# Feed-forward start-up: queue for the gated-activation stores, and the order of the Strassen operand preparation around the first direct products

A Trainium2 kernel in Tile, reviewed for correctness before it was run.

## The reference

~~~python
import jax, jax.numpy as jnp
from jax import lax
import numpy as np
D_MODEL = 1024
BATCH = 1
SEQ = 1024
DEPTH = 1
CHUNK = 64
N_META = 16
HEAD_DIM = 64
Q_BLOCK = 128
POOL_WINDOWS = (2, 4, 8, 16)
N_POOL_GROUPS = 4
POOL_WIDTH = D_MODEL // 4
POOL_GROUP = POOL_WIDTH // N_POOL_GROUPS
FOX_HEADS = (3 * D_MODEL // 8) // HEAD_DIM
FOX_WIDTH = FOX_HEADS * HEAD_DIM
SB_HEADS = (3 * D_MODEL // 8) // HEAD_DIM
SB_WIDTH = SB_HEADS * HEAD_DIM
MIX_WIDTH = POOL_WIDTH + FOX_WIDTH + SB_WIDTH
IN_WIDTH = POOL_WIDTH + 3 * FOX_WIDTH + FOX_HEADS + 3 * SB_WIDTH
IN_SPLITS = (
    POOL_WIDTH,
    POOL_WIDTH + FOX_WIDTH,
    POOL_WIDTH + 2 * FOX_WIDTH,
    POOL_WIDTH + 3 * FOX_WIDTH,
    POOL_WIDTH + 3 * FOX_WIDTH + FOX_HEADS,
    POOL_WIDTH + 3 * FOX_WIDTH + FOX_HEADS + SB_WIDTH,
    POOL_WIDTH + 3 * FOX_WIDTH + FOX_HEADS + 2 * SB_WIDTH,
)
D_FF = ((8 * D_MODEL // 3 + 255) // 256) * 256
EPS = 1e-6
kernel_name = 'hymba_pool_fox_stickbreak_trunk'
def rmsnorm(x, g):
    x32 = x.astype(jnp.float32)
    y = x32 * lax.rsqrt(jnp.mean(x32 * x32, axis=-1, keepdims=True) + EPS)
    return (y * g.astype(jnp.float32)).astype(x.dtype)
def head_rmsnorm(y, gain, n_heads):
    b, l, _ = y.shape
    y32 = y.reshape(b, l, n_heads, HEAD_DIM).astype(jnp.float32)
    y32 = y32 * lax.rsqrt(jnp.mean(y32 * y32, axis=-1, keepdims=True) + EPS)
    return (y32.reshape(b, l, n_heads * HEAD_DIM) * gain.astype(jnp.float32)).astype(y.dtype)
def split_heads(t, n_heads):
    b, l, _ = t.shape
    return t.reshape(b, l, n_heads, HEAD_DIM).transpose(0, 2, 1, 3)
def query_blocks(t):
    l = t.shape[2]
    t = t.reshape(t.shape[:2] + (l // Q_BLOCK, Q_BLOCK) + t.shape[3:])
    return jnp.moveaxis(t, 2, 0)
def merge_blocks(o):
    nblk, b, h, q, d = o.shape
    o = jnp.moveaxis(o, 0, 2).reshape(b, h, nblk * q, d)
    return o.transpose(0, 2, 1, 3).reshape(b, nblk * q, h * d)
def multiscale_pool_mixer(u, pool_w, pool_scale):
    b, l, _ = u.shape
    ug = u.reshape(b, l, N_POOL_GROUPS, POOL_GROUP).astype(jnp.float32)
    cs = jnp.cumsum(ug, axis=1)
    cs0 = jnp.concatenate([jnp.zeros_like(cs[:, :1]), cs], axis=1)
    t1 = jnp.arange(1, l + 1)[:, None]
    win = jnp.array(POOL_WINDOWS, dtype=jnp.int32)[None, :]
    lo = jnp.maximum(t1 - win, 0)
    window_sum = cs - cs0[:, lo, jnp.arange(N_POOL_GROUPS)[None, :]]
    mean = window_sum / (t1 - lo).astype(jnp.float32)[None, :, :, None]
    d = (mean - ug).astype(u.dtype)
    mixed = jnp.einsum('blgc,gcd->blgd', d, pool_w)
    return mixed.reshape(b, l, POOL_WIDTH) * pool_scale
def forgetting_attention(q, k, v, log_f):
    c = jnp.cumsum(log_f.astype(jnp.float32), axis=1).transpose(0, 2, 1)
    l = q.shape[2]
    pos = jnp.arange(l)
    k32 = k.astype(jnp.float32)
    scale = HEAD_DIM ** -0.5
    def block(args):
        qb, cb, tq = args
        s = jnp.einsum('bhqd,bhkd->bhqk', qb.astype(jnp.float32), k32) * scale
        s = s + cb[..., None] - c[:, :, None, :]
        s = jnp.where(pos[None, :] <= tq[:, None], s, -jnp.inf)
        p = jax.nn.softmax(s, axis=-1)
        return jnp.einsum('bhqk,bhkd->bhqd', p.astype(v.dtype), v)
    o = lax.map(block, (query_blocks(q), query_blocks(c), pos.reshape(-1, Q_BLOCK)))
    return merge_blocks(o)
def stick_breaking_attention(q, k, v):
    l = q.shape[2]
    pos = jnp.arange(l)
    k32 = k.astype(jnp.float32)
    scale = HEAD_DIM ** -0.5
    def block(args):
        qb, tq = args
        z = jnp.einsum('bhqd,bhkd->bhqk', qb.astype(jnp.float32), k32) * scale
        strict = pos[None, :] < tq[:, None]
        log_beta = jax.nn.log_sigmoid(z)
        log_1m = jnp.where(strict, jax.nn.log_sigmoid(-z), 0.0)
        later = lax.cumsum(log_1m, axis=3, reverse=True) - log_1m
        a = jnp.where(strict, jnp.exp(log_beta + later), 0.0)
        return jnp.einsum('bhqk,bhkd->bhqd', a.astype(v.dtype), v)
    o = lax.map(block, (query_blocks(q), pos.reshape(-1, Q_BLOCK)))
    return merge_blocks(o)
def setup_inputs(seed: int = 0) -> dict:
    key = jax.random.key(seed)
    ks = jax.random.split(key, 15)
    f32 = jnp.float32
    n = jax.random.normal
    return {
        'x': n(ks[0], (BATCH, SEQ, D_MODEL), f32),
        'meta_tokens': n(ks[1], (N_META, D_MODEL), f32),
        'norm1': 1.0 + 0.05 * n(ks[2], (DEPTH, D_MODEL), f32),
        'w_in': n(ks[3], (DEPTH, D_MODEL, IN_WIDTH), f32) * D_MODEL ** -0.5,
        'forget_bias': jax.random.uniform(ks[4], (DEPTH, FOX_HEADS), f32, 1.0, 4.0),
        'pool_w': n(ks[5], (DEPTH, N_POOL_GROUPS, POOL_GROUP, POOL_GROUP), f32) * POOL_GROUP ** -0.5,
        'pool_scale': 1.0 + 0.1 * n(ks[6], (DEPTH, POOL_WIDTH), f32),
        'fox_out_gain': 1.0 + 0.05 * n(ks[7], (DEPTH, FOX_WIDTH), f32),
        'sb_out_gain': 1.0 + 0.05 * n(ks[8], (DEPTH, SB_WIDTH), f32),
        'w_out': n(ks[9], (DEPTH, MIX_WIDTH, D_MODEL), f32) * MIX_WIDTH ** -0.5,
        'norm2': 1.0 + 0.05 * n(ks[10], (DEPTH, D_MODEL), f32),
        'w_gate': n(ks[11], (DEPTH, D_MODEL, D_FF), f32) * D_MODEL ** -0.5,
        'w_up': n(ks[12], (DEPTH, D_MODEL, D_FF), f32) * D_MODEL ** -0.5,
        'w_down': n(ks[13], (DEPTH, D_FF, D_MODEL), f32) * D_FF ** -0.5,
        'final_norm': 1.0 + 0.05 * n(ks[14], (D_MODEL,), f32),
    }
def reference(x, meta_tokens, norm1, w_in, forget_bias, pool_w, pool_scale, fox_out_gain,
              sb_out_gain, w_out, norm2, w_gate, w_up, w_down, final_norm):
    b, s_len, _ = x.shape
    l = N_META + s_len
    l_pad = -(-l // Q_BLOCK) * Q_BLOCK
    meta = jnp.broadcast_to(meta_tokens[None].astype(x.dtype), (b, N_META, D_MODEL))
    h = jnp.concatenate([meta, x, jnp.zeros((b, l_pad - l, D_MODEL), x.dtype)], axis=1)
    for i in range(DEPTH):
        a = rmsnorm(h, norm1[i])
        proj = a @ w_in[i]
        u, qf, kf, vf, fl, qs, ks_, vs = jnp.split(proj, IN_SPLITS, axis=-1)
        y_pool = multiscale_pool_mixer(u, pool_w[i], pool_scale[i])
        log_f = jax.nn.log_sigmoid(fl.astype(jnp.float32) + forget_bias[i].astype(jnp.float32))
        y_fox = forgetting_attention(split_heads(qf, FOX_HEADS), split_heads(kf, FOX_HEADS),
                                     split_heads(vf, FOX_HEADS), log_f)
        y_fox = head_rmsnorm(y_fox, fox_out_gain[i], FOX_HEADS)
        y_sb = stick_breaking_attention(split_heads(qs, SB_HEADS), split_heads(ks_, SB_HEADS),
                                        split_heads(vs, SB_HEADS))
        y_sb = head_rmsnorm(y_sb, sb_out_gain[i], SB_HEADS)
        h = h + jnp.concatenate([y_pool, y_fox, y_sb], axis=-1) @ w_out[i]
        a = rmsnorm(h, norm2[i])
        h = h + (jax.nn.silu(a @ w_gate[i]) * (a @ w_up[i])) @ w_down[i]
    h = rmsnorm(h, final_norm)
    return h[:, N_META:N_META + s_len]
_drawn_inputs = setup_inputs
def setup_inputs(seed=0):
    import zlib
    import numpy as np
    out = dict(_drawn_inputs(seed))
    spreads = {}
    factors = {}
    for name, (base, spread) in spreads.items():
        noise = np.random.default_rng([zlib.crc32(name.encode()), seed]).standard_normal(out[name].shape)
        drawn = base * np.exp(spread * noise) if base else spread * noise
        out[name] = __import__('jax').numpy.asarray(drawn.astype(out[name].dtype))
    for name, factor in factors.items():
        out[name] = (out[name] * factor).astype(out[name].dtype)
    return out
~~~

## The kernel before

This version passed the check below.

Parts that the change does not touch are left out, as marked.

~~~python
from contextlib import ExitStack
import concourse.bass as bass
import concourse.tile as tile
from concourse import mybir
from concourse.masks import make_identity
from concourse._compat import with_exitstack
F32 = mybir.dt.float32
F32R = mybir.dt.float32r
BF16 = mybir.dt.bfloat16
AF = mybir.ActivationFunctionType
ALU = mybir.AluOpType
PSUM = bass.MemoryType.PSUM
D = 1024
KD = 8
NM = 16
SEQ = 1024
L = NM + SEQ
NH = 6
FF = 22
EPS = 1e-6
NB = 9
T0 = 528
KPIECES = ((0, 264), (264, 264), (528, 512))
NEG = -1e30
# ... lines 25 to 44 left out
):
    nc = tc.nc
    V, S, G, PE = nc.vector, nc.scalar, nc.gpsimd, nc.tensor
    def pool(name, side=None, space=None, bufs=1):
# ... lines 49 to 53 left out
        return tc.tile_pool(name=name, bufs=bufs, reuse_waits="tile", **kw)
    uid = [0]
    def T(p, shape, dt, tag, bufs=1):
        uid[0] += 1
        return p.tile(list(shape), dt, tag=tag, bufs=bufs, name=f"{tag}_{uid[0]}")
    PAIRS = [((i >= 3), (2 + i - 3 if i >= 3 else 11 + i), 2 * (i % 3), (2 + i - 3 if i >= 3 else 5 + i))
# ... lines 60 to 76 left out
    MMB, SB_, OB = 2, 4, 2
    WB = 5
# ... lines 79 to 84 left out
    ident = cst.tile([128, 128], F32, name="ident")
    make_identity(nc, ident)
    identb = cst.tile([128, 128], BF16, name="identb")
    V.tensor_copy(identb, ident)
    n1 = cst.tile([128, KD], F32, name="n1")
    nc.scalar.dma_start(n1, norm1)
    n2 = cst.tile([128, KD], F32, name="n2")
    nc.scalar.dma_start(n2, norm2)
    gn = cst.tile([128, 6], F32, name="gn")
    nc.scalar.dma_start(gn, gains)
    psc = cst.tile([128, 2], F32, name="psc")
    nc.scalar.dma_start(psc, pool_scale)
    fb = cst.tile([6, 1], F32, name="fb")
    nc.scalar.dma_start(fb, fbias)
    epst = cst.tile([128, 1], F32, name="epst")
    V.memset(epst, EPS)
    mhalf = cst.tile([128, NB], F32, name="mhalf")
    V.memset(mhalf, -0.5)
    sel = cst.tile([128, NH], F32R, name="sel")
# ... lines 104 to 110 left out
    for strict in range(2):
        m = cst.tile([128, 128], BF16, name=f"cmask{strict}")
# ... lines 113 to 118 left out
    hmean = cst.tile([128, 128], F32R, name="hmean")
# ... lines 120 to 128 left out
    def wpart(c, hf):
        raw = T(r1, [128, 2, 128], F32, "wr", 4)
        nc.sync.dma_start(raw, w_in[c, :, 2 * hf:2 * hf + 2, :])
        wh = T(r1, [128, 2, 128], F32R, "wh", WB)
        hi_pool(wh, raw)
        wl = T(r1, [128, 2, 128], F32R, "wl", WB)
        WPE[0].tensor_tensor(wl, raw, wh, ALU.subtract)
        return wh, wl
    WPE = [V]
    def wflat(parts):
        return [(parts[k // 2][0][:, k % 2, :], parts[k // 2][1][:, k % 2, :]) for k in range(KD)]
    def wload(c):
        return wflat([wpart(c, hf) for hf in range(4)])
# ... lines 142 to 163 left out
    for k in range(KD):
        raws[k] = T(sp_, [128, L], F32, "xr", 4)
        nc.sync.dma_start(raws[k], xT[:, k, :])
        if k % 2 == 0:
            wq = wpart(C0, k // 2)
# ... lines 169 to 174 left out
        for t0, n in ((0, T0), (T0, 512)):
            rw = raws[k][:, t0:t0 + n]
            S.activation(xhi(k, t0, n), rw, AF.Copy, scale=n1[:, k:k + 1])
            V.scalar_tensor_tensor(xlo(k, t0, n), rw, n1[:, k:k + 1], xhi(k, t0, n), ALU.mult, ALU.subtract)
        if k >= 2:
            square(k - 2)
# ... lines 181 to 191 left out
    sql = T(sp_, [128, L], F32R, "sq", 2)
    V.tensor_tensor(sql, acc, sqh, ALU.subtract)
    for i, (t0, n) in enumerate(KPIECES):
        PE.matmul(sums[i][:, :n], ones, sqh[:, t0:t0 + n], start=True, stop=False)
# ... lines 196 to 203 left out
    def forget_weights():
        flr = T(sp_, [128, KD, 6], F32, "flr")
        nc.sync.dma_start(flr, w_fl)
        zero_r(G, wfl)
        fv = flr.rearrange("p a b -> p (a b)")
        V.tensor_copy(wfl[:, 0:48], fv)
        V.tensor_tensor(wfl[:, 64:112], fv, wfl[:, 0:48], ALU.subtract)
        zero_r(G, csum)
    def forget_gates():
# ... lines 213 to 232 left out
        hi_pool(csum[0:6, :], fl)
        G.tensor_tensor(csum[32:38, :], fl, csum[0:6, :], ALU.subtract)
    def proj_piece(w, t0, n, out_):
        p = mm("mm", [128, 512], MMB)
# ... lines 237 to 250 left out
    def queries(pr, j, p):
# ... lines 252 to 254 left out
        for h in range(2):
# ... lines 256 to 259 left out
            S.copy(hi[b:b + 64, :], t[a:a + 64, :])
            (V if first or h else G).tensor_tensor(lo[a:a + 64, :], t[a:a + 64, :], hi[a:a + 64, :], ALU.subtract)
    def keys(pr, t0, n, p):
        t = T(at, [128, 512], F32, "pt", 3)
        V.tensor_tensor(t[:, :n], p[:, :n], rbc[:, t0:t0 + n], ALU.mult)
        for h in range(2):
# ... lines 266 to 270 left out
            hi_pool(dh, src)
            (V if first else G).tensor_tensor(dl, src, dh, ALU.subtract)
    def values(pr, cv):
        w = wload(cv)
# ... lines 275 to 278 left out
        def turn(t, b0, nb):
# ... lines 280 to 285 left out
            for i0, rows, ni in (((0, NM, 1), (1, 128, 2)) if b0 == 0 else ((0, 128, nb),)):
                for h in range(2):
# ... lines 288 to 290 left out
                    S.copy(dh, src)
                    V.tensor_tensor(dl, src, dh, ALU.subtract)
        for t0, n, b0, nb in ((0, NM + 256, 0, 3), (NM + 256, 256, 3, 2), (T0, 512, 5, 4)):
            o = []
# ... lines 295 to 336 left out
    def head_norm(op, gi, yt, last=False):
# ... lines 338 to 342 left out
        sl = T(at, [128, 512], F32R, "nt", 2)
        V.tensor_tensor(sl, sq, sh, ALU.subtract)
        pm = mm("o", [128, 512], OB)
        PE.matmul(pm, hmean, sh, start=True, stop=False)
# ... lines 347 to 368 left out
    FGS = 4
    DEEP = (1, 1, 1, 1, 2, 2, 3, 3)
    SBM, SBR = 6, {0: (0, 1, 3, 4), 4: (), 5: (0, 2, 4)}
    sb_count = [0]
    def sb_scores(pr, h, t, _):
        pr.pt = []
        for ii in range(2):
            nk, pcs = pieces(2 * t + ii)
            if t > 1 or pr is not prs[5]:
                P = T(ap_, [128, L], F32, "P", 4)
            elif ii == 0:
                both = T(ap_, [128, L], F32, "P", 4)
                P = both[:, :NM + 128 * (2 * t + 1)]
            else:
                P = both[:, L - nk:]
            prev = None
            for k0, k1 in reversed(pcs):
# ... lines 386 to 398 left out
                V.tensor_tensor_scan(r[:, ::-1], e[:, ::-1], (e if on_dve else r)[:, ::-1],
                                     0.0 if prev is None else prev[:, 0:1], ALU.add, ALU.max if on_dve else ALU.add)
                V.tensor_tensor(P[:, k0:k1], s, r, ALU.subtract)
                prev = r
            S.activation(P[:, :nk], P[:, :nk], AF.Exp)
# ... lines 404 to 412 left out
    def fox_scores(pr, h, t, cb):
        pr.pt = []
        for ii in range(2):
            nk, pcs = pieces(2 * t + ii)
            P = T(ap_, [128, L], F32, "P", 4)
# ... lines 418 to 430 left out
    def weighted(pr, h, t, ptiles, po):
# ... lines 432 to 441 left out
        S.copy(ph[:, :256], tp[:, :256])
        V.tensor_tensor(pl[:, :256], tp[:, :256], ph[:, :256], ALU.subtract)
        av(0, (ph[:, :256], pl[:, :256]), 0, True)
        kbs = list(range(1, nkb))
        for g in range(0, len(kbs), 2):
# ... lines 447 to 457 left out
            for a, b in rngs:
                S.copy(ph[:, a:b], tpf[:, a:b])
                V.tensor_tensor(pl[:, a:b], tpf[:, a:b], ph[:, a:b], ALU.subtract)
            for gi, kb in enumerate(pair):
                c = 128 if kb == nkb - 1 else 0
                av(kb, (ph[:, 256 * gi + c:256 * gi + 256], pl[:, 256 * gi + c:256 * gi + 256]), c, False)
            yield 0.5
    def attention():
# ... lines 466 to 468 left out
        def back(p, h, t, pts):
# ... lines 470 to 474 left out
            if h == 1 and tt == 0:
# ... lines 476 to 479 left out
                else:
                    yh, yl = [T(at, [128, 512], F32R, "q1", 6) if j else T(x0, [128, T0], F32R, "xb", 8)[:, :512]
                              for _ in range(2)]
                    (hi_pool if j else S.copy)(yh, yo)
                    V.tensor_tensor(yl, yo, yh, ALU.subtract)
                    last_y[j] = (yh, yl)
                    if j == 1:
# ... lines 487 to 510 left out
    def pool_pieces(ci):
# ... lines 512 to 514 left out
        for g in range(2):
            nc.sync.dma_start(pw[64 * g:64 * g + 64, 64 * g:64 * g + 64], pool_w[2 * ci + g])
        pwh = T(ap_, [128, 128], F32R, "pwh")
        S.copy(pwh, pw)
        pwl = T(ap_, [128, 128], F32R, "pwl")
        V.tensor_tensor(pwl, pw, pwh, ALU.subtract)
        late = []
        def mix(s0, n, dh, dl):
# ... lines 523 to 530 left out
        for t0, m in ((0, 264), (248, 280), (512, 272), (768, 272)):
# ... lines 532 to 553 left out
            for g in range(2):
                win = 2 << (2 * ci + g)
                r = slice(64 * g, 64 * g + 64)
                V.scalar_tensor_tensor(dd[r, :n], lv[-2 + g][r, NM:m], 1.0 / win, u[r, NM:m],
                                       ALU.mult, ALU.subtract)
            dh = T(ap_, [128, 512], F32R, "r", 3)
            hi_pool(dh[:, :n], dd[:, :n])
            dl = T(ap_, [128, 512], F32R, "r", 3)
            V.tensor_tensor(dl[:, :n], dd[:, :n], dh[:, :n], ALU.subtract)
            while late:
                mix(*late.pop())
# ... lines 565 to 569 left out
    def split_weights(g, c):
# ... lines 571 to 573 left out
        if g == 0:
            for q in range(4):
                raw = T(r1, [128, 2, 128], F32, "wr", 4).rearrange("p a b -> p (a b)")
                qs = slice(256 * q, 256 * q + 256)
                nc.sync.dma_start(raw, w_out[128 * c:128 * c + 128, qs])
                hi_pool(wh[:, qs], raw)
                G.tensor_tensor(wl[:, qs], raw, wh[:, qs], ALU.subtract)
        else:
            for q in range(2):
                raw = T(regions["wo"], [128, 512], F32, "wor", 2)
                qs = slice(512 * q, 512 * q + 512)
                nc.sync.dma_start(raw, w_out[128 * c:128 * c + 128, qs])
                hi_pool(wh[:, qs], raw)
                G.tensor_tensor(wl[:, qs], raw, wh[:, qs], ALU.subtract)
        return wh, wl
    def split_y(c, j):
        raw = T(x0, [128, T0], F32, "xb", 8)[:, :512] if regions["wo"] is None else T(regions["wo"], [128, 512], F32, "yr", 3)
        nc.sync.dma_start(raw, ysd[c][:, 512 * j:512 * j + 512])
        yh = T(x0, [128, T0], F32R, "xb", 8)[:, :512]
        hi_pool(yh, raw)
        yl = T(x0, [128, T0], F32R, "xb", 8)[:, :512]
        G.tensor_tensor(yl, raw, yh, ALU.subtract)
        return yh, yl
    def out_block(b, tb, yy, ws):
        ts_ = slice(128 * tb, 128 * tb + 128)
        for dh in range(2):
            ds = slice(512 * dh, 512 * dh + 512)
            p = mm("mm", [128, 512], MMB)
            i = 0
            for (yh, yl), (wh, wl) in zip(yy, ws):
                for y_, w_ in ((yh, wh), (yh, wl), (yl, wh)):
                    PE.matmul(p, y_[:, ts_], w_[:, ds], start=i == 0, stop=i == 3 * len(ws) - 1)
                    i += 1
            V.tensor_tensor(h[b][:, ds], p, h[b][:, ds], ALU.add)
            yield 0.65 * len(ws)
    def out_load(g, j):
        if g not in wts:
            wts[g] = [split_weights(g, c) for c in OGROUPS[g]]
        return [last_y[j] if c == PAIRS[5][3] else split_y(c, j) for c in OGROUPS[g]]
    def out_part(g, j, yy=None):
        if yy is None:
            yy = out_load(g, j)
        for tb in range(4):
            yield from out_block(4 * j + tb, tb, yy, wts[g])
    def out_last(j):
        step = out_part(len(OGROUPS) - 1, j, ylast[j])
        for tb in range(4):
            b = 4 * j + tb
            next(step)
            next(step)
            hs = T(x0, [128, D + 32], F32, "xa", 4)[:, :D]
            S.activation(hs, h[b], AF.Square, accum_out=ssq2[:, b:b + 1])
            if j:
                S.activation(r2[:, b:b + 1], ssq2[:, b:b + 1], AF.Ln, scale=1.0 / D, bias=epst[:, 0:1])
                S.activation(r2[:, b:b + 1], r2[:, b:b + 1], AF.Exp, scale=-0.5)
            else:
                G.tensor_scalar(r2[:, b:b + 1], ssq2[:, b:b + 1], 1.0 / D, EPS, ALU.mult, ALU.add)
                G.tensor_tensor(r2[:, b:b + 1], r2[:, b:b + 1], mhalf[:, 0:1], ALU.pow)
            S.activation(hs, h[b], AF.Copy, scale=r2[:, b:b + 1])
            nc.sync.dma_start(hsd[b], h[b])
            hss[b] = hs
            yield 1.3
    def turn_block(b):
        j, tb = b // 4, b % 4
        for g in range(2):
            tp = mm("s", [128, 4, 128], SB_) if j else mm("o", [128, 4, 128], OB)
            for k in range(4):
                PE.transpose(tp[:, k, :], hss[b][:, 128 * (4 * g + k):128 * (4 * g + k) + 128], ident)
            V.tensor_tensor(bf[g, j][:, :, 128 * tb:128 * tb + 128], tp,
                            n2[:, 4 * g:4 * g + 4].unsqueeze(2).to_broadcast([128, 4, 128]), ALU.mult)
    def split_block(b):
        j, ts_ = b // 4, slice(128 * (b % 4), 128 * (b % 4) + 128)
        for g in range(2):
            S.copy(bs[g, j][0][:, :, ts_], bf[g, j][:, :, ts_])
            V.tensor_tensor(bs[g, j][1][:, :, ts_], bf[g, j][:, :, ts_], bs[g, j][0][:, :, ts_], ALU.subtract)
    OGROUPS = ((5, 2), (3, 4), (0, 1), (6, 7))
    wts, bf, bs, hss, last_y = {}, {}, {}, {}, {}
    dpool = ctx.enter_context(tc.tile_pool(name="dp", bufs=1, space=bass.MemoryType.DRAM))
    ysd = {c: dpool.tile([128, SEQ], F32, name=f"ysd{c}") for c in range(8)}
    hsd = [dpool.tile([128, D], F32, name=f"hsd{b}") for b in range(8)]
    gsd = [dpool.tile([128, SEQ], F32, name=f"gsd{c}") for c in range(FF)]
    ssq2 = cst.tile([128, 8], F32, name="ssq2")
    r2 = cst.tile([128, 8], F32, name="r2")
    prs = [Pair() for _ in range(6)]
    class Stream:
        def __init__(self, g, boost=0):
            self.g, self.at, self.on, self.boost = g, 0.0, True, boost
        def step(self):
            try:
                with tc.high_priority(offset=self.boost):
                    c = next(self.g)
                if c is None:
                    return False
                self.at += c
            except StopIteration:
                self.on = False
            return True
        def finish(self):
            while self.on:
                self.step()
    def interleave(a, at_, f, ft):
        f0, a0 = f.at, a.at
        while a.on:
            if f.on and f.at - f0 < ft and (f.at - f0) * at_ <= (a.at - a0) * ft:
                f.step()
            elif not a.step():
                break
        while f.on and f.at - f0 < ft:
            f.step()
    def chain(*gs):
        for g in gs:
            yield from g
    def after(g, n, s):
        for i, c in enumerate(g):
            yield c
            if i == n:
                yield from s
    regions = {"wo": None}
    h = {}
    def open_out():
        first = out_load(0, 1)
        for b in (4, 5, 6, 7, 0, 1, 2, 3):
            h[b] = T(hp, [128, D], F32, "x1", 8)
            nc.sync.dma_start(h[b], xtok[NM + 128 * b:NM + 128 * b + 128, :])
        r1_stack.close()
        wos.enter_context(x0_stack.pop_all())
        regions["wo"] = wos.enter_context(pool("wo", side="right"))
        yield from out_part(0, 1, first)
    wos = ExitStack()
    project_first(prs[0], PAIRS[0][1])
    st_stack.close()
    at_stack = ExitStack()
    ap_ = at_stack.enter_context(pool("ap"))
    def filler():
        for p in range(1, 6):
            gen = project(prs[p], PAIRS[p][1])
            if p == 1:
                gen = after(gen, FGS, forget_gates())
            for ci in range(2):
                if p == POOLS[ci]:
                    yield from pool_pieces(ci)
            yield from gen
        yield from open_out()
        for g, j in ((0, 0), (1, 1), (1, 0), (2, 1), (2, 0)):
            yield from out_part(g, j)
    SBC, FOXC = 65.0, 38.0
    PC, UC = 32.6, 12.0
    AHEAD, X4, X5, X6 = 12.0, 20.0, 43.0, 12.0
    BOOST = 300
    POOLS = (2, 4)
    GOALS = (PC + 8, PC + 4, PC, PC + UC, PC - AHEAD + X4, X5)
    att, f = Stream(attention(), BOOST), Stream(filler())
    goal = AHEAD
    for p in range(6):
        goal += GOALS[p]
        interleave(att, FOXC if PAIRS[p][0] else SBC * (0.7 if p == 5 else 1), f, goal - f.at)
    f.finish()
    g = len(OGROUPS) - 1
    ylast = {1: out_load(g, 1)}
    y6 = split_y(OGROUPS[g][0], 0)
    f = Stream(out_last(1))
    interleave(att, SBC * 0.3, f, X6)
    f.finish()
    ylast[0] = [y6, last_y[0]]
    at_stack.close()
    attn_stack.close()
    wp = ctx.enter_context(pool("wp"))
    e1 = ctx.enter_context(pool("e1"))
    e2_stack = ExitStack()
    e2 = e2_stack.enter_context(pool("e2"))
    HB = [128, 4, 512]
    def split_quarter(a):
        wh = T(wp, [128, 4, 128], F32R, "wh", 8)
        S.copy(wh, a)
        wl = T(wp, [128, 4, 128], F32R, "wl", 8)
        V.tensor_tensor(wl, a, wh, ALU.subtract)
        return wh, wl
    def raw_chunk(src, c, p, tag, bufs):
        raw = T(p, [128, KD, 128], F32, tag, bufs)
        nc.sync.dma_start(raw, src[c])
        return raw[:, 0:4, :], raw[:, 4:8, :]
    def product(p, ws, xs_, first):
        i = 0
        for k in range(4):
            for ww, xx in ((0, 0), (0, 1), (1, 0)):
                PE.matmul(p, ws[ww][:, k, :], xs_[xx][:, k, :], start=first and i == 0, stop=i == 11,
                          skip_group_check=True)
                i += 1
    for _ in range(3):
        T(wp, [128, 512], F32, "sg", 3)
    for g in range(2):
        bf[g, 1] = T(e2, HB, F32, "f", 4)
        bs[g, 1] = [T(e1, HB, F32R, "s", 4) for _ in range(2)]
    for b in range(4, 8):
        turn_block(b)
        split_block(b)
    PAIR0 = (0, 1)
    with tc.high_priority(offset=0):
        dw = {(c, m): [split_quarter(a) for a in raw_chunk((w_gate, w_up)[m], c, wp, "raw", 3)]
              for c in PAIR0 for m in range(2)}
    for _ in out_last(0):
        pass
    for g in range(2):
        bf[g, 0] = T(e2, HB, F32, "f", 4)
    for b in range(4):
        turn_block(b)
    wos.close()
    hp_stack.close()
    rt_stack = ExitStack()
    rt = rt_stack.enter_context(pool("rt", side="right"))
    def parts(p, tag, bufs, a):
        hi, lo = [T(p, HB, F32R, tag, bufs) for _ in range(2)]
        S.copy(hi, a)
        V.tensor_tensor(lo, a, hi, ALU.subtract)
        return hi, lo
    def store(c, j, g):
        nc.scalar.dma_start(gsd[c][:, 512 * j:512 * j + 512], g)
    def direct(c, j):
        gu = []
        for m in range(2):
            p = mm("s", [128, 512], SB_)
            for kh in range(2):
                product(p, dw[c, m][kh], bs[kh, j], kh == 0)
            if m == 0:
                sg = T(wp, [128, 512], F32, "sg", 3)
                S.activation(sg, p, AF.Silu)
            else:
                V.tensor_tensor(sg, sg, p, ALU.mult)
        store(c, j, sg)
    t3f = T(rt, HB, F32, "t", 10)
    G.tensor_tensor(t3f, bf[1, 1], bf[0, 1], ALU.subtract)
    t3 = parts(rt, "t", 10, t3f)
    for g in range(2):
        bs[g, 0] = [T(rt, HB, F32R, "t", 10) for _ in range(2)]
    for b in range(4):
        split_block(b)
    for c in PAIR0:
        direct(c, 1)
    G.tensor_tensor(bf[0, 1], bf[0, 1], bf[0, 0], ALU.subtract)
    t1 = parts(rt, "t", 10, bf[0, 1])
    G.tensor_tensor(bf[1, 1], bf[1, 1], bf[0, 1], ALU.subtract)
    t2 = parts(rt, "t", 10, bf[1, 1])
    G.tensor_tensor(bf[1, 0], bf[1, 0], bf[1, 1], ALU.subtract)
    t4 = parts(e1, "s", 4, bf[1, 0])
    for c in PAIR0:
        direct(c, 0)
    e2_stack.close()
    po_stack = ExitStack()
    po = po_stack.enter_context(pool("po"))
    for _ in range(10):
        T(po, [128, 512], F32, "cg", 10)
    for _ in range(4):
        T(po, [128, 512], F32, "tmp", 4)
    def strassen(src, c0):
        a00, a01 = raw_chunk(src, c0, wp, "raw", 3)
        a10, a11 = raw_chunk(src, c0 + 1, po, "raw", 2)
        def comb(x, y):
            t = T(po, [128, 4, 128], F32, "ss", 3)
            G.tensor_tensor(t, x, y, ALU.subtract)
            return t
        p, r, q = mm("mm", [128, 512], MMB), mm("s", [128, 512], SB_), mm("s", [128, 512], SB_)
        def tmp(x, y):
            t = T(po, [128, 512], F32, "tmp", 4)
            V.tensor_tensor(t, x, y, ALU.add)
            return t
        def result(x, y):
            t = T(po, [128, 512], F32, "cg", 10)
            V.tensor_tensor(t, x, y, ALU.add)
            return t
        w1 = split_quarter(a00)
        s1 = T(po, [128, 4, 128], F32, "ss", 3)
        G.tensor_tensor(s1, a10, a11, ALU.add)
        s2 = comb(s1, a00)
        w6 = split_quarter(s2)
        product(p, w1, bs[0, 0], True)
        u1 = T(po, [128, 512], F32, "tmp", 4)
        S.copy(u1, p)
        product(r, w6, t2, True)
        u2 = tmp(r, u1)
        w5 = split_quarter(s1)
        product(q, w5, t1, True)
        w7 = split_quarter(comb(a00, a10))
        product(r, w7, t3, False)
        u3 = tmp(r, u1)
        c11 = result(q, u3)
        w2 = split_quarter(a01)
        product(p, w2, bs[1, 0], False)
        w4 = split_quarter(a11)
        product(r, w4, t4, False)
        c10 = result(r, u1)
        w3 = split_quarter(comb(a01, s2))
        product(q, w3, bs[1, 1], False)
        c01 = result(q, u2)
        return {(0, 0): p, (1, 0): c10, (0, 1): c01, (1, 1): c11}
    for c0 in range(2, FF, 2):
        gate = strassen(w_gate, c0)
        for key, x in gate.items():
            if key == (0, 0):
                gate[key] = T(po, [128, 512], F32, "cg", 10)
            S.activation(gate[key], x, AF.Silu)
        up = strassen(w_up, c0)
        for key, x in up.items():
            g = gate[key]
            (V if key == (0, 0) else G).tensor_tensor(g, g, x, ALU.mult)
            store(c0 + key[0], key[1], g)
    po_stack.close()
    rt_stack.close()
    dn = ctx.enter_context(pool("dn", side="right"))
    fnb = T(dn, [128, D], F32, "fnb")
    half = T(dn, [128, 2], F32, "half")
    nc.sync.dma_start(fnb, final_norm.to_broadcast([128, D]))
    OUTB = 4
    def hidden(c, j):
        raw = T(wp, [128, 512], F32, "sg", 3)
        nc.sync.dma_start(raw, gsd[c][:, 512 * j:512 * j + 512])
        gh, gl = [T(wp, [128, 512], F32R, t, 8) for t in ("wh", "wl")]
        S.copy(gh, raw)
        V.tensor_tensor(gl, raw, gh, ALU.subtract)
        raw = T(wp, [128, D], F32, "raw", 3)
        nc.sync.dma_start(raw, w_down[128 * c:128 * c + 128, :])
        dw_ = []
        for dh in range(2):
            ds = slice(512 * dh, 512 * dh + 512)
            wh, wl = [T(wp, [128, 512], F32R, t, 8) for t in ("wh", "wl")]
            S.copy(wh, raw[:, ds])
            V.tensor_tensor(wl, raw[:, ds], wh, ALU.subtract)
            dw_.append((wh, wl))
        return (gh, gl), dw_
    def finish(b, ps_):
        hb = T(dn, [128, D], F32, "h", 4)
        nc.sync.dma_start(hb, hsd[b])
        for dh in range(2):
            ds = slice(512 * dh, 512 * dh + 512)
            V.tensor_tensor(hb[:, ds], ps_[dh], hb[:, ds], ALU.add)
            if b == 3:
                sc = T(dn, [128, 512], F32, "fq", OUTB)
                S.activation(sc, hb[:, ds], AF.Square, scale=D ** -0.5, accum_out=half[:, dh:dh + 1])
        rb = r2[:, b:b + 1]
        if b == 3:
            V.tensor_scalar(rb, half[:, 0:1], half[:, 1:2], EPS, ALU.add, ALU.add)
        else:
            sc = T(dn, [128, D], F32, "fq", OUTB)
            S.activation(sc, hb, AF.Square, scale=D ** -0.5, accum_out=ssq2[:, b:b + 1])
            V.tensor_scalar(rb, ssq2[:, b:b + 1], EPS, None, ALU.add)
        G.tensor_tensor(rb, rb, mhalf[:, 0:1], ALU.pow)
        ot = T(dn, [128, D], F32, "fq", OUTB)
        cut = D // 2 if b == 3 else D
        for d0 in range(0, D, cut):
            ds = slice(d0, d0 + cut)
            V.scalar_tensor_tensor(ot[:, ds], hb[:, ds], rb, fnb[:, ds], ALU.mult, ALU.mult)
            (nc.scalar if d0 else nc.sync).dma_start(out[128 * b:128 * b + 128, ds], ot[:, ds])
    for j in (1, 0):
        banks = {}
        for i in range(8):
            tag, bufs = (("s", SB_), ("s", SB_), ("s", SB_), ("s", SB_), ("mm", MMB), ("mm", MMB), ("o", OB), ("o", OB))[i]
            banks[i // 2, i % 2] = mm(tag, [128, 512], bufs)
        def add(c, hid, tb, dh):
            gg, dw_ = hid
            for gi, wi in ((0, 0), (0, 1), (1, 0)):
                PE.matmul(banks[tb, dh], gg[gi][:, 128 * tb:128 * tb + 128], dw_[dh][wi],
                          start=c == 0 and (gi, wi) == (0, 0), stop=c == FF - 1 and gi == 1, skip_group_check=True)
        for c in range(FF - 2):
            hid = hidden(c, j)
            for tb in range(4):
                for dh in range(2):
                    add(c, hid, tb, dh)
        hids = [(c, hidden(c, j)) for c in range(FF - 2, FF)]
        for tb in range(4):
            for dh in range(2):
                for c, hid in hids:
                    add(c, hid, tb, dh)
            finish(4 * j + tb, [banks[tb, 0], banks[tb, 1]])
def kernel(x, meta_tokens, norm1, w_in, forget_bias, pool_w, pool_scale, fox_out_gain, sb_out_gain,
           w_out, norm2, w_gate, w_up, w_down, final_norm):
    import numpy as np
    import concourse.bacc as bacc
    from concourse.bass_utils import run_bass_kernel_spmd
    a = {k: np.asarray(v) for k, v in dict(
        x=x, meta=meta_tokens, n1=norm1, win=w_in, fb=forget_bias, pw=pool_w, psc=pool_scale, fg=fox_out_gain,
        sg=sb_out_gain, wo=w_out, n2=norm2, wg=w_gate, wu=w_up, wd=w_down, fn=final_norm).items()}
    hrow = np.concatenate([a["meta"], a["x"][0]], axis=0)
    win = a["win"][0]
    wmain = np.concatenate([win[:, :1408], win[:, 1414:]], axis=1)
    def tiled(w):
        return w.reshape(KD, 128, -1, 128).transpose(2, 1, 0, 3)
    def cols(v):
        return v.reshape(-1, 128).T
    host = [
        ("xT", hrow.T.reshape(KD, 128, L).transpose(1, 0, 2)),
        ("xtok", hrow),
        ("w_in", tiled(wmain)),
        ("w_fl", win[:, 1408:1414].reshape(KD, 128, 6).transpose(1, 0, 2)),
        ("fbias", a["fb"][0].reshape(6, 1)),
        ("pool_w", a["pw"][0]),
        ("pool_scale", cols(a["psc"][0])),
        ("gains", np.concatenate([cols(a["fg"][0]), cols(a["sg"][0])], axis=1)),
        ("w_out", a["wo"][0]),
        ("norm1", cols(a["n1"][0])),
        ("norm2", cols(a["n2"][0])),
        ("w_gate", tiled(a["wg"][0])),
        ("w_up", tiled(a["wu"][0])),
        ("w_down", a["wd"][0]),
        ("final_norm", a["fn"].reshape(1, D)),
    ]
    nc = bacc.Bacc("TRN2", target_bir_lowering=False, num_devices=1)
    arrays, args = {}, []
    for name, arr in host:
        arr = np.ascontiguousarray(arr)
        arrays[f"in_{name}"] = arr
        args.append(nc.dram_tensor(f"in_{name}", arr.shape, mybir.dt.from_np(arr.dtype), kind="ExternalInput").ap())
    o = nc.dram_tensor("out_0", (SEQ, D), F32, kind="ExternalOutput").ap()
    with tile.TileContext(nc, schedule_with_timeline_sim=True) as tc:
        hymba_trunk(tc, *args, o)
    r = run_bass_kernel_spmd(nc, [arrays], core_ids=[0])
    return r.results[0]["out_0"].reshape(1, SEQ, D)
~~~

## The change

The change issues the stores of the gated activations to DRAM from the sync queue, so the scalar engine's instruction stream is left to copies and activations. It also moves the construction of `t3f` and `t3` behind `split_block(0..3)` and the two `direct(c, 1)` products, which do not need them. The splits and the first gate/up products thus come earlier in program order, and all Strassen differences are formed together just before they are used. The arithmetic stays the same.

~~~diff
--- before.py
+++ after.py
@@ -786,9 +786,9 @@
         S.copy(hi, a)
         V.tensor_tensor(lo, a, hi, ALU.subtract)
         return hi, lo
     def store(c, j, g):
-        nc.scalar.dma_start(gsd[c][:, 512 * j:512 * j + 512], g)
+        nc.sync.dma_start(gsd[c][:, 512 * j:512 * j + 512], g)
     def direct(c, j):
         gu = []
         for m in range(2):
             p = mm("s", [128, 512], SB_)
@@ -799,17 +799,17 @@
                 S.activation(sg, p, AF.Silu)
             else:
                 V.tensor_tensor(sg, sg, p, ALU.mult)
         store(c, j, sg)
-    t3f = T(rt, HB, F32, "t", 10)
-    G.tensor_tensor(t3f, bf[1, 1], bf[0, 1], ALU.subtract)
-    t3 = parts(rt, "t", 10, t3f)
     for g in range(2):
         bs[g, 0] = [T(rt, HB, F32R, "t", 10) for _ in range(2)]
     for b in range(4):
         split_block(b)
     for c in PAIR0:
         direct(c, 1)
+    t3f = T(rt, HB, F32, "t", 10)
+    G.tensor_tensor(t3f, bf[1, 1], bf[0, 1], ALU.subtract)
+    t3 = parts(rt, "t", 10, t3f)
     G.tensor_tensor(bf[0, 1], bf[0, 1], bf[0, 0], ALU.subtract)
     t1 = parts(rt, "t", 10, bf[0, 1])
     G.tensor_tensor(bf[1, 1], bf[1, 1], bf[0, 1], ALU.subtract)
     t2 = parts(rt, "t", 10, bf[1, 1])
~~~

## The check

The check is the build for the chip, then a run in the instruction-level simulator with its race detector on. The run must end, and the outputs must be finite and agree with the reference within bounds. The ways it can end:

A. it passes
B. a data race: two accesses to the same memory (SBUF, PSUM or DRAM) that nothing orders, a PSUM bank conflict among them
C. a semaphore race: a wait that different increments can meet, or an increment or clear that is not ordered with a wait and can change what the wait sees
D. deadlock or hang: instructions wait on each other for ever, whether the build finds the cycle, the simulator stops, or the run times out
E. NaN or inf turns up in an output or on the way
F. wrong values: finite, but they differ from the reference by more than the check allows
G. a read of memory that was never written or still holds another tile's data, or an access out of bounds
H. the build refuses the kernel: no space, an operand or instruction that the hardware rules do not allow, or a check of the builder such as low-precision accumulation
I. the chip stops the program with an error

## The review, before the run

**Slots of tag "t" (least trusted).** `rt` has 10 slots of this tag, and 11 tiles are drawn.
- The old order was `t3f`, `t3` (2), `bs[0,0]` (2), `bs[1,0]` (2), `t1` (2), `t2` (2). The eleventh tile, the low part of `t2`, followed a dead `t3f` that was also the oldest tile.
- The new order is `bs[0,0]` (2), `bs[1,0]` (2), `t3f`, `t3` (2), `t1` (2), `t2` (2). The oldest tile is now the high part of `bs[0,0]`, which `product(p, w1, bs[0, 0], True)` reads until the last trip of the `c0` loop.
- With strict rotation, the low part of `t2` would wait for `bs[0,0]`, whose readers sit in the same `strassen` calls that need `t2`. That would be a build-time deadlock.
- Tile instead takes a slot at first write from the slots free at that moment. `t3f` has one writer and two readers, `S.copy(hi, a)` and `V.tensor_tensor(lo, a, hi, ...)` in `parts`, all before `t1`.
- When the low part of `t2` is written, the live tiles are `bs` 4, `t3` 2, `t1` 2 and the high part of `t2`, nine in all. The tenth slot is the one `t3f` gave back, so it fits exactly.

**First-write order.** `split_block(0)` first writes `bs[0,0]` high, low, then `bs[1,0]` high, low, matching the `T(rt, ...)` calls. Those writes depend on `turn_block(0..3)`, which is earlier. `t3f` now queues behind them, and nothing before it needs `t3`. No cycle.

**In-place differences.** `t3f` is `bf[1,1] - bf[0,1]` and must see the original values. `direct(c, 1)` touches only `dw`, `bs[kh, 1]`, PSUM, `sg` and `gsd[c]`. The first overwrite, `G.tensor_tensor(bf[0, 1], bf[0, 1], bf[0, 0], ...)`, still follows `t3`. `split_block(0..3)` reads `bf[g,0]` before `bf[1,0]` is overwritten for `t4`. All values are unchanged.

**Tag "s" in `e1`.** `t4` needs two of four slots. `bs[0,1]` is last read in `direct(c, 1)`, so both its slots are free; `bs[1,1]` stays live for `w3`. This is unchanged.

**Memory taken over from closed pools.** `rt` opens after `wos.close()` and `hp_stack.close()`, as before. Individual slots now hold different tiles, but every access to the old tiles precedes `rt` in program order. Later pools over `rt` or `po` wait per tile in the same way.

**Stores.** `store` reads `sg` or a `cg` tile and writes `gsd[c]`, a DRAM pool tile that `hidden` reads back.
- The Trainium skill's DMA page warns that one queue does not order a later read after an earlier write; only the completion semaphore does. Tile tracks the DRAM tile and emits that wait.
- The kernel that passed already relies on this: `nc.sync.dma_start(hsd[b], h[b])` is read back by `nc.sync.dma_start(hb, hsd[b])`.
- Reuse of `sg` (3) and `cg` (10) waits on the store's completion. Each `c0` trip draws seven `cg` tiles, all dead by its end.

**Head-of-line blocking on sync.** A store waiting for its product may delay later weight loads. The queue is filled in an order that respects dependencies and slots, so this costs time but forms no cycle. It is a plain fp32 copy, legal on sync.

**PSUM.** `direct` still draws from "s" (4 banks) and the accumulation order in `product` is untouched. No new bank pairing arises.

**Uninitialised reads.** Four `split_block` calls fill all 512 columns of every `bs[g,0]`; `t3f` is written whole before `parts` reads it.

**Space and numerics.** Tile sizes and `bufs` are the same, and each value comes from the same operations on the same operands.

Chances: A 88%, B 2%, C 1%, D 6%, E 0.5%, F 1%, G 0.5%, H 1%, I 0%.

Forecast: A

## The result

The version passed the check. It also gave the right result on a Trainium2 chip.

## An earlier try

An earlier version of this change deadlocked:

~~~text
DeadlockException: Deadlock detected!
Tile t_2041_8337 (needed by I-8339, InstTensorTensor from kernel.py::787) is waiting for a slot of tag 't' of pool 'rt' (bufs=10); all of that tag's slots are held by t_2025_8195, t_2026_8196, t_2027_8197, t_2028_8198, t_2035_8323, t_2036_8326, t_2037_8327, t_2038_8331, t_2039_8332, t_2040_8336.
Tile raw_2212_9196 (needed by I-9197, InstDMACopy from kernel.py::753) is waiting for a slot of tag 'raw' of pool 'wp' (bufs=3); all of that tag's slots are held by raw_2123_8761, raw_2153_8905, raw_2182_9052.
Tile raw_2183_9054 (needed by I-9055, InstDMACopy from kernel.py::753) is waiting for a slot of tag 'raw' of pool 'po' (bufs=2); all of that tag's slots are held by raw_2124_8763, raw_2154_8907.
Tile ss_2148_8880 (needed by I-8881, InstTensorTensor from kernel.py::832) is waiting for a slot of tag 'ss' of pool 'po' (bufs=3); all of that tag's slots are held by ss_2130_8772, ss_2131_8774, ss_2138_8824.
[cut]
~~~

From that version to this one:

~~~diff
--- before.py
+++ after.py
@@ -802,24 +802,24 @@
         store(c, j, sg)
     for g in range(2):
         bs[g, 0] = [T(rt, HB, F32R, "t", 10) for _ in range(2)]
     for b in range(4):
         split_block(b)
     for c in PAIR0:
         direct(c, 1)
     t3f = T(rt, HB, F32, "t", 10)
     G.tensor_tensor(t3f, bf[1, 1], bf[0, 1], ALU.subtract)
+    t3 = parts(rt, "t", 10, t3f)
     G.tensor_tensor(bf[0, 1], bf[0, 1], bf[0, 0], ALU.subtract)
     t1 = parts(rt, "t", 10, bf[0, 1])
     G.tensor_tensor(bf[1, 1], bf[1, 1], bf[0, 1], ALU.subtract)
     t2 = parts(rt, "t", 10, bf[1, 1])
     G.tensor_tensor(bf[1, 0], bf[1, 0], bf[1, 1], ALU.subtract)
-    t3 = parts(rt, "t", 10, t3f)
     t4 = parts(e1, "s", 4, bf[1, 0])
     for c in PAIR0:
         direct(c, 0)
     e2_stack.close()
     po_stack = ExitStack()
     po = po_stack.enter_context(pool("po"))
     for _ in range(10):
         T(po, [128, 512], F32, "cg", 10)
     for _ in range(4):
~~~

## Which parts matter

Each of these was run through the same check:

- the change without its part at lines 790 to 790 (from `nc.scalar.dma_start(gsd[c][:, 512 * j:512 * j + 512], g)`) of the kernel before: passed the check
- the change without its part at lines 803 to 805 (from `t3f = T(rt, HB, F32, "t", 10)`) of the kernel before: passed the check

## Why

**The slots of tag `"t"` decide.** The tag has 10 slots and 11 tiles are drawn from it. In the passing order these are `bs[0, 0]` and `bs[1, 0]` (4), `t3f`, `t3` (2), `t1` (2) and `t2` (2).

`t3f` has one writer, `G.tensor_tensor(t3f, bf[1, 1], bf[0, 1], ALU.subtract)`. It has two readers, both inside `t3 = parts(rt, "t", 10, t3f)`: `S.copy(hi, a)` and `V.tensor_tensor(lo, a, hi, ALU.subtract)`. Both come before `t1` and `t2`, so `t3f` can be released while those are being made.

The low part of `t2` is the eleventh draw. At its first write nine others are live: `bs` 4, `t3` 2, `t1` 2 and the high part of `t2`. It fits in the slot that `t3f` gives back.

**The earlier try shows the slip.** There, `t3 = parts(rt, "t", 10, t3f)` stood after `t1` and `t2`. In code order the holders come first: four `bs` tiles, `t3f`, two of `t1`, two of `t2`, and the high part of `t3`. That is ten. The waiter comes next, the low part of `t3`.

The message agrees. `t_2041_8337` is needed by its writer at line 787, the `V.tensor_tensor(lo, a, hi, ...)` of `parts`, and ten tiles hold the tag. Counting the draws, `t_2025` to `t_2028` are `bs`, `t_2035` is `t3f`, `t_2036` to `t_2039` are `t1` and `t2`, and `t_2040` is the high part of `t3`.

The waiting instruction is itself a reader of `t3f`, so that slot cannot come free before it runs. The other nine are read by that instruction or by products later in the code. Moving the one line to just after `t3f` removed the deadlock.

**In-place differences.** `t3f` reads `bf[1, 1]` and `bf[0, 1]` before `G.tensor_tensor(bf[0, 1], bf[0, 1], bf[0, 0], ALU.subtract)` overwrites one of them. `direct(c, 1)` writes neither. Making `t3f` after that overwrite would have given finite wrong values (not run). `split_block(b)` also reads `bf[g, 0]` before `bf[1, 0]` is replaced for `t4`.

**Complete writes.** `split_block` runs for `b` 0 to 3 and each call fills 128 columns, so all 512 columns of each `bs[g, 0]` are written before a product reads them.

**The stores.** `store` now issues on `nc.sync`, as does the reload in `hidden`. By the Trainium skill's page on DMA, a shared queue does not make a later read see an earlier write. The read is ordered because `gsd[c]` is a tile of a DRAM pool, so its write and read are tracked and waited for. The kernel before already did this on one queue with `nc.sync.dma_start(hsd[b], h[b])` and `nc.sync.dma_start(hb, hsd[b])`. `sg` and `cg` slots are held until the store that reads them completes.

**The runs with a part left out.** The version with the store still on `nc.scalar` passed, so the move does not lean on the new queue. The version without the part at lines 803 to 805 also passed. It is not stated whether the later copy of these lines stayed in that run; on either reading the new queue works with `t3f` made at the old place.

**Not settled.** The deadlock message is cut, and its waits on `raw` and `ss` are not traced here. They fit work held up behind the missing low part of `t3`: the version that differs only in the place of that one line passed. Whether the change makes the kernel faster is not shown.

## On a chip

A simulator pass alone leaves open whether the chip, where one DMA queue does not order a later read behind an earlier write (the Trainium skill's page on DMA), returns the same values from `gsd`. Here the result settles it for the run made: the version gave the right result on a Trainium2 chip. Nothing shown gives the cost or gain in time of putting the stores on the sync queue.

## The review in hindsight

The review was right, and the step that decided it was the count on tag `"t"`: "the live tiles are `bs` 4, `t3` 2, `t1` 2 and the high part of `t2`, nine in all", together with the remark that both readers of `t3f` come before `t1`. That is the very property the earlier try lacked, and the review named this tag as the place least to be trusted. It also saw that strict rotation would have deadlocked here; the pass bears out its reading that any free slot serves.

One step was thinner than the rest. For the sync queue it said that it "is filled in an order that respects dependencies and slots, so this costs time but forms no cycle", without following a particular store and the loads behind it. The pass bears out that no cycle forms; it shows nothing about the cost in time.

## What to carry to other kernels

When a block of tile-making lines is moved, list the tiles of each tag in the new order of their first writes and count the live tiles at every first write beyond `bufs`. A short-lived source tile should be consumed before the long-lived tiles fill the tag: if the instruction that needs a slot also reads the tile holding the only one that could come free, the build deadlocks, as it did in the earlier try. When stores and reloads of one DRAM buffer share a DMA queue, look for a tracked completion wait, because the queue itself gives no order between a write and a later read.
